# A change to a kernel

A Trainium2 kernel in Tile. Each change is traced through the code before it is run; then its result is given, and at the end why.

## The inputs

From the reference program:

~~~python
D_MODEL = 1024
BATCH = 1
SEQ = 256
DEPTH = 2
HEAD_DIM = 64
A_HEADS = 4
IDX_HEADS = 8
IDX_DIM = 64
DSA_TOPK_MAX = 256
DSA_IDX_SCALE = (IDX_HEADS ** -0.5) * (IDX_DIM ** -0.5)
B_HEADS = 4
MOBA_BLOCK = 256
MOBA_TOPK = 3
MOBA_Q_CHUNK = 64
C_HEADS = 8
Q_BLOCK = 128
D_FF = 2816
ROPE_THETA = 10000.0
RMS_EPS = 1e-6
A_WIDTH = A_HEADS * HEAD_DIM
B_WIDTH = B_HEADS * HEAD_DIM
C_WIDTH = C_HEADS * HEAD_DIM
MIX_WIDTH = A_WIDTH + B_WIDTH + C_WIDTH
IN_SIZES = (A_WIDTH, HEAD_DIM, HEAD_DIM, IDX_HEADS * IDX_DIM, IDX_DIM, IDX_HEADS,
            B_WIDTH, B_WIDTH, B_WIDTH,
            C_WIDTH, C_WIDTH, C_WIDTH, C_HEADS, C_WIDTH)
IN_WIDTH = sum(IN_SIZES)
kernel_name = "hybrid_dsa_moba_fox_macaron"
_drawn_inputs = setup_inputs
def setup_inputs(seed: int = 0) -> dict:
    key = jax.random.key(seed)
    ks = jax.random.split(key, 24)
    def w(k, shape, fan_in):
        return jax.random.normal(k, shape, jnp.float32) * (fan_in ** -0.5)
    def gain(k, shape):
        return 1.0 + 0.05 * jax.random.normal(k, shape, jnp.float32)
    return {
        "x": jax.random.normal(ks[0], (BATCH, SEQ, D_MODEL), jnp.float32),
        "ffn1_norm": gain(ks[1], (DEPTH, D_MODEL)),
        "ffn1_w_gate": w(ks[2], (DEPTH, D_MODEL, D_FF), D_MODEL),
        "ffn1_w_up": w(ks[3], (DEPTH, D_MODEL, D_FF), D_MODEL),
        "ffn1_w_down": w(ks[4], (DEPTH, D_FF, D_MODEL), D_FF),
        "mix_norm": gain(ks[5], (DEPTH, D_MODEL)),
        "w_in": w(ks[6], (DEPTH, D_MODEL, IN_WIDTH), D_MODEL),
        "forget_bias": jax.random.uniform(ks[7], (DEPTH, C_HEADS), jnp.float32, 1.0, 4.0),
        "a_q_norm": gain(ks[8], (DEPTH, HEAD_DIM)),
        "a_k_norm": gain(ks[9], (DEPTH, HEAD_DIM)),
        "b_q_norm": gain(ks[10], (DEPTH, HEAD_DIM)),
        "b_k_norm": gain(ks[11], (DEPTH, HEAD_DIM)),
        "c_q_norm": gain(ks[12], (DEPTH, HEAD_DIM)),
        "c_k_norm": gain(ks[13], (DEPTH, HEAD_DIM)),
        "w_out": w(ks[14], (DEPTH, MIX_WIDTH, D_MODEL), MIX_WIDTH),
        "ffn2_norm": gain(ks[15], (DEPTH, D_MODEL)),
        "ffn2_w_gate": w(ks[16], (DEPTH, D_MODEL, D_FF), D_MODEL),
        "ffn2_w_up": w(ks[17], (DEPTH, D_MODEL, D_FF), D_MODEL),
        "ffn2_w_down": w(ks[18], (DEPTH, D_FF, D_MODEL), D_FF),
    }
def setup_inputs(seed=0):
    import zlib
    import numpy as np
    out = dict(_drawn_inputs(seed))
    spreads = {}
    factors = {'a_q_norm': 6.051,
     'a_k_norm': 5.381,
     'b_q_norm': 6.539,
     'b_k_norm': 7.018,
     'c_q_norm': 6.051,
     'c_k_norm': 5.632}
    for name, (base, spread) in spreads.items():
        noise = np.random.default_rng([zlib.crc32(name.encode()), seed]).standard_normal(out[name].shape)
        drawn = base * np.exp(spread * noise) if base else spread * noise
        out[name] = __import__('jax').numpy.asarray(drawn.astype(out[name].dtype))
    for name, factor in factors.items():
        out[name] = (out[name] * factor).astype(out[name].dtype)
    return out
~~~

## The kernel

This version passes the check below. Parts that the changes do not touch are left out, as marked.

~~~python
import itertools
from contextlib import ExitStack
import numpy as np
import concourse.bass as bass
import concourse.tile as tile
from concourse import mybir
from concourse._compat import with_exitstack
F32 = mybir.dt.float32
F32R = mybir.dt.float32r
I32 = mybir.dt.int32
AF = mybir.ActivationFunctionType
ALU = mybir.AluOpType
AX = mybir.AxisListType
PSUM = bass.MemoryType.PSUM
P = 128
S = 256
D = 1024
KT = D // P
DFF = 2816
NF = DFF // P
DEPTH = 2
HD = 64
TOPK = 64
EPS = 1e-6
NEG = -1e30
IDX_SCALE = (8 ** -0.5) * (64 ** -0.5)
RSQRT_MAGIC = 1597463007.0 - (1 << 22) - (1 << 30)
RAW_BUFS = 5
SPLIT_BUFS = 8
HID_BUFS = 6
NC = DFF // 512
HELD = 6
OUT_TAIL = 3
AC_ORDER = """
# ... lines 35 to 39 left out
HALVES_AHEAD = 2
WARM = 6
BRIDGE = 3
B_TURN, A_ROPE, B_STEP, A_ROOT, A_TURN, SUMS_STEP, MASK_STEP = 18.5, 19.1, 20, 24, 26.8, 25.3, 28.4
CHUNKS = [
# ... lines 45 to 53 left out
OUT_ORDER = [2, 3, 0, 1, 4, 5, 6, 7]
class Weights:
    def __init__(self, tc, raw_pool, split_pool):
        self.nc = tc.nc
        self.raw_pool, self.split_pool = raw_pool, split_pool
        self.raws, self.units = [], []
        self.raw_tiles, self.split_tiles, self.srcs = {}, {}, {}
        self.left = []
        self.by_hand = 0
        self.n_dma = self.n_raw_done = self.n_split = self.n_low = self.n_used = 0
    def add_raw(self, shape, parts):
        self.raws.append((shape, parts))
        self.left.append(0)
        return len(self.raws) - 1
    def add_unit(self, raw, view, n, shape):
        self.units.append((raw, view, n, shape))
        self.left[raw] += 1
    def issue(self):
        while self.n_dma < len(self.raws) and self.n_dma < self.n_raw_done + RAW_BUFS:
            shape, parts = self.raws[self.n_dma]
            n = shape[0] * shape[1]
            t = self.raw_pool.tile([P, 2048], F32, name="raw", tag="raw")
            self.raw_tiles[self.n_dma] = t[:, :n].rearrange("p (a b) -> p a b", a=shape[0])
            if self.n_dma >= self.by_hand:
                for i in range(len(parts)):
                    self.load(self.n_dma, i)
            self.n_dma += 1
    def load(self, raw, i):
        at, src = self.raws[raw][1][i]
        self.nc.sync.dma_start(self.raw_tiles[raw][at], src)
    def pump(self, count=1, low=None):
        for _ in range(count):
            if self.n_split - self.n_used >= SPLIT_BUFS - 1:
                return
            if self.n_split < len(self.units):
                self.high()
            if self.n_low < self.n_split - (self.n_split < len(self.units)):
                self.low(low)
    def high_tiles(self):
        raw, view, n, shape = self.units[self.n_split]
        src = view(self.raw_tiles[raw])
        h = self.split_pool.tile([P, 1024], F32R, name="wh", tag="wh")
        l = self.split_pool.tile([P, 1024], F32R, name="wl", tag="wl")
        hv = h[:, :n].rearrange("p (a b) -> p a b", a=shape)
        lv = l[:, :n].rearrange("p (a b) -> p a b", a=shape)
        self.split_tiles[self.n_split] = (hv, lv)
        self.srcs[self.n_split] = src
        self.n_split += 1
        return src, hv, lv
    def high(self):
        src, hv, _ = self.high_tiles()
        self.nc.scalar.copy(hv, src)
    def low(self, engine=None):
        hv, lv = self.split_tiles[self.n_low]
        (engine or self.nc.vector).tensor_tensor(lv, self.srcs[self.n_low], hv.bitcast(F32), op=ALU.subtract)
        self.low_done()
    def low_done(self):
        del self.srcs[self.n_low]
        raw = self.units[self.n_low][0]
        self.n_low += 1
        self.left[raw] -= 1
        if self.left[raw] == 0:
            self.n_raw_done += 1
            self.issue()
    def take(self):
        while self.n_low <= self.n_used:
            self.low()
        r = self.split_tiles.pop(self.n_used)
        self.n_used += 1
        return r
@with_exitstack
def kernel_body(ctx: ExitStack, tc: tile.TileContext, x, ffn1_norm, ffn1_w_gate, ffn1_w_up, ffn1_w_down,
# ... lines 126 to 128 left out
    cp = ctx.enter_context(tc.tile_pool(name="cp", bufs=1))
    raw_pool = ctx.enter_context(tc.tile_pool(name="raw", bufs=RAW_BUFS))
    split_pool = ctx.enter_context(tc.tile_pool(name="split", bufs=SPLIT_BUFS))
    xp = ctx.enter_context(tc.tile_pool(name="xp", bufs=1))
    hp = ctx.enter_context(tc.tile_pool(name="hp", bufs=HID_BUFS))
    tp = ctx.enter_context(tc.tile_pool(name="tp", bufs=9))
    sm = ctx.enter_context(tc.tile_pool(name="sm", bufs=4))
    at = ctx.enter_context(tc.tile_pool(name="at", bufs=1))
    pp = ctx.enter_context(tc.tile_pool(name="pp", bufs=4))
    dram = ctx.enter_context(tc.tile_pool(name="dram", bufs=1, space=bass.MemoryType.DRAM))
    psum = ctx.enter_context(tc.tile_pool(name="psum", bufs=4, space=PSUM))
    ctx.enter_context(tc.manual_schedule())
    V, A, G, T = nc.vector, nc.scalar, nc.gpsimd, nc.tensor
    def bank(tag):
        return psum.tile([P, 512], F32, name="ps_" + tag, tag=tag)
    def tmp(n):
        return tp.tile([P, 512], F32, name="tmp", tag="tmp")[:, :n]
    trunk = xp.tile([P, 2, D], F32, name="trunk")
    cst = cp.tile([P, 512], F32, name="cst")
    ident = cp.tile([P, P], F32, name="ident")
    rows, more_rows = tmp(P)[:16], tmp(P)[:32]
    gT = cp.tile([P, 48], F32, name="gT")
    def load_gains(to, g, eng):
        eng.dma_start(to, g.rearrange("l (k p) -> (l k) p", p=P))
    def turn_gains():
        ps = bank("gu")
        T.transpose(ps[:, :16], rows, ident[:16, :16])
        V.tensor_copy(gT[:, 0:16], ps[:, :16])
    ones = cp.tile([P, P], F32, name="ones")
    G.memset(ones, 1.0)
    minus_half = cp.tile([P, 32], F32, name="minus_half")
# ... lines 160 to 162 left out
    def load_x(mp):
        cols = slice(256 * mp, 256 * mp + 256)
        nc.sync.dma_start(trunk[:, :, cols], x[0].rearrange("(t p) d -> p t d", p=P)[:, :, cols])
    load_x(0)
    load_gains(rows, ffn1_norm, nc.scalar)
    A.activation(tmp(P), ones, AF.Exp)
    def head_gains(l):
        gb = cp.tile([P, 6, HD], F32, name="gb", tag="gb")
        for i, g in enumerate((a_q_norm, a_k_norm, b_q_norm, b_k_norm, c_q_norm, c_k_norm)):
            nc.sync.dma_start(gb[:, i], bass.AP(tensor=g.tensor, offset=g.offset + l * HD, ap=[[0, P], [1, HD]]))
        return gb
    W = Weights(tc, raw_pool, split_pool)
    def add_ffn(wg, wu, wd, first=False):
        gsrc, usrc, dsrc = (w.rearrange("(k p) c -> p k c", p=P) for w in (wg, wu, wd))
        def units(r, us=(0, 1)):
            for i in us:
                W.add_unit(r, lambda r, i=i: r[:, 2 * i:2 * i + 2], D, 2)
        def chunk(c, hf, kind, cuts=(slice(0, 4),)):
            ks = slice(4 * hf, 4 * hf + 4)
            if c < NC:
                parts = [((gsrc if kind == "g" else usrc)[:, ks, 512 * c:512 * c + 512], 0)]
            else:
                parts = [(gsrc[:, ks, 512 * c:], 0), (usrc[:, ks, 512 * c:], 256)]
            return W.add_raw((4, 512), [(np.s_[:, k, o:o + v.shape[2]], v[:, k]) for k in cuts for v, o in parts])
        def downs(n):
            for _ in range(0, n, 2):
                k = done[0]
                done[0] += 2
                r = W.add_raw((2, D), [(np.s_[:], dsrc[:, k:k + 2, :])])
                for i in range(2):
                    W.add_unit(r, lambda r, i=i: r[:, i:i + 1, :], D, 1)
        done = [0]
        for c in range(NC):
            if first and c == 0:
                each = [slice(k, k + 1) for k in range(4)]
                r = [chunk(c, 0, kind, each) for kind in "gu"]
                for i in range(2):
                    for kind in range(2):
                        units(r[kind], (i,))
                for kind in "gu":
                    units(chunk(c, 1, kind, (slice(0, 2), slice(2, 4))))
                continue
            for hf in range(2):
                units(chunk(c, hf, "g"))
            units(chunk(c, 0, "u"))
            if c:
                downs(2 if c == NC - 1 else 4)
            units(chunk(c, 1, "u"))
        units(chunk(NC, 0, "gu"))
        downs(2)
        units(chunk(NC, 1, "gu"))
        downs(HELD)
    def add_mixer(wi, wo):
        isrc = wi.rearrange("(k p) c -> p k c", p=P)
        osrc = wo.rearrange("(k p) c -> p k c", p=P)
        for _, cols in CHUNKS:
            n = sum(c[1] for c in cols)
            for hf in range(2):
                r = W.add_raw((4, n), [(np.s_[:, :, o:o + w], isrc[:, 4 * hf:4 * hf + 4, c:c + w])
                                       for c, w, o in cols])
                for i in range(2):
                    W.add_unit(r, lambda r, i=i: r[:, 2 * i:2 * i + 2, :], 2 * n, 2)
        for j in range(0, 8, 2):
            k0 = OUT_ORDER[j]
            r = W.add_raw((2, D), [(np.s_[:], osrc[:, k0:k0 + 2, :])])
            for i in range(2):
                W.add_unit(r, lambda r, i=i: r[:, i:i + 1, :], D, 1)
    for l in range(DEPTH):
        add_ffn(ffn1_w_gate[l], ffn1_w_up[l], ffn1_w_down[l], l == 0)
        add_mixer(w_in[l], w_out[l])
        add_ffn(ffn2_w_gate[l], ffn2_w_up[l], ffn2_w_down[l])
    W.by_hand = 4
# ... lines 235 to 244 left out
    for m in range(2):
        W.load(2, m)
    load_gains(more_rows[0:16], mix_norm, nc.sync)
    load_gains(more_rows[16:32], ffn2_norm, nc.sync)
    for m in range(2):
        W.load(3, m)
    W.n_raw_done += RAW_BUFS - 4
    W.issue()
    fb = cp.tile([P, DEPTH, 8], F32, name="fb")
    def load_small():
        nc.sync.dma_start(cst, const)
        nc.sync.dma_start(fb, bass.AP(tensor=forget_bias.tensor, offset=forget_bias.offset,
                                      ap=[[0, P], [8, DEPTH], [1, 8]]))
    tri = cst[:, 0:128]
    future = cst[:, 128:256]
    cs = cst[:, 256:512].rearrange("p (t c) -> p t c", t=2)
    causal = cp.tile([P, 3 * P], F32, name="causal")
    cq = [at.tile([P, 8, HD], F32, name=f"cq{t}", tag=f"cq{t}") for t in range(2)]
    ck = [at.tile([P, 8, HD], F32, name=f"ck{t}", tag=f"ck{t}") for t in range(2)]
    va = [at.tile([P, 8, HD], F32, name=f"va{t}", tag=f"va{t}") for t in range(2)]
    vA = [at.tile([P, HD], F32, name=f"vA{t}", tag=f"vA{t}") for t in range(2)]
    vB = [at.tile([P, 4, HD], F32, name=f"vB{t}", tag=f"vB{t}") for t in range(2)]
    def mm(o, l, r, start, stop):
        T.matmul(o, l, r, start=start, stop=stop, skip_group_check=True)
    def mm3(o, lhs, rhs, start, stop):
        mm(o, lhs[0], rhs[0], start, False)
        mm(o, lhs[0], rhs[1], False, False)
        mm(o, lhs[1], rhs[0], False, stop)
    def rsqrt(dst, src, per, n, tag):
        y = sm.tile([P, 32], F32, name="y_" + tag, tag="y_" + tag, bufs=1)[:, :n]
        V.tensor_scalar(dst, src, per, EPS, op0=ALU.mult, op1=ALU.add)
        G.tensor_tensor(y, dst, minus_half[:, :n], op=ALU.pow)
        return y
    class Norm:
        def __init__(self, which, l):
            self.col = 16 * which + 8 * l
            self.x = xp.tile([P, KT, 2, S], F32R, name="xhl", tag="xhl")
            self.h, self.l = self.x[:, :, 0], self.x[:, :, 1]
            self.ss = sm.tile([P, 4], F32, name="ss4", tag="ss4")
        def high(self, m, src):
            A.activation(self.h[:, m], src, AF.Copy, scale=gT[:, self.col + m:self.col + m + 1])
        def low(self, m, src):
            V.scalar_tensor_tensor(self.l[:, m], src, gT[:, self.col + m:self.col + m + 1],
                                   self.h[:, m].bitcast(F32), op0=ALU.mult, op1=ALU.subtract)
        def turn(self, mp):
            ps = bank("acc").rearrange("p (m s) -> p m s", m=2)
            for t in range(2):
                for i in range(2):
                    T.transpose(ps[:, i, t * P:(t + 1) * P], trunk[:, t, (2 * mp + i) * P:(2 * mp + i + 1) * P], ident)
            return ps
        def half(self, c):
            ps = [self.turn(2 * c + i) for i in range(2)]
            srcs = [(4 * c + i, ps[i // 2][:, i % 2]) for i in range(4)]
            for m, src in srcs:
                self.high(m, src)
            for m, src in srcs:
                self.low(m, src)
            for t in range(2):
                self.squares(t, c)
        def squares(self, t, c):
            A.activation(tmp(512), trunk[:, t, 512 * c:512 * c + 512], AF.Square,
                         accum_out=self.ss[:, 2 * c + t:2 * c + t + 1])
        def sums(self):
            a = sm.tile([P, 2], F32, name="msq", tag="msq")
            V.tensor_tensor(a, self.ss[:, 0:2], self.ss[:, 2:4], op=ALU.add)
            self.r = rsqrt(a, a, 1.0 / D, 2, "n")
    def more_gains():
        ps = bank("acc")
        T.transpose(ps[:, :32], more_rows, ident[:32, :32])
        A.copy(gT[:, 16:48], ps[:, :32])
    def to_memory(tiles, n, name):
        sc = dram.tile([len(tiles) * P, 4, n * 32], F32, name=name, tag=name, bufs=2)
        for t, x in enumerate(tiles):
            o = tmp(n * P)
            V.transpose(o.rearrange("p (j b c) -> p b j c", j=4, b=n), x.rearrange("p (b j c) -> p b j c", b=n, j=4))
            nc.sync.dma_start(sc[t * P:(t + 1) * P], o.rearrange("p (j x) -> p j x", j=4))
        return sc
    def from_memory(sc, to, eng):
        for j in range(4):
            eng.dma_start(to[32 * j:32 * j + 32], sc[:, j].rearrange("(i r) x -> r i x", r=32))
    def tokens(o, q, hid, w, start, stop, cols=slice(0, 512)):
        t, c = q % 2, q // 2
        mm3(o, [h[:, t * P:(t + 1) * P] for h in hid], [v[:, 0, 512 * c + cols.start:512 * c + cols.stop] for v in w],
            start, stop)
    def residual(q, ps, factor, cols=slice(0, 512)):
        t, c = q % 2, q // 2
        d = trunk[:, t, 512 * c + cols.start:512 * c + cols.stop]
        V.scalar_tensor_tensor(d, ps, factor, d, op0=ALU.mult, op1=ALU.add)
        return d
    def ffn(norm, nxt, aside=None, first=False):
        hid, due, step = {}, [], [0]
        def after(n, fn):
            due.append((step[0] + n, fn))
        def stepped(pumps=2):
            step[0] += 1
            for x in [x for x in due if x[0] <= step[0]]:
                due.remove(x)
                x[1]()
            W.pump(pumps)
        def down(k):
            w = W.take()
            for q in range(4):
                tokens(acc[q], q, hid[k], w, k == 0, False)
            del hid[k]
            stepped()
        def finish(ks, early):
            ws = [(k, W.take()) for k in ks]
            dst = out[0].rearrange("(t p) d -> p t d", p=P)
            n = len(ks) - 2
            for q in range(3):
                for k, w in ws[:n]:
                    tokens(acc[q], q, hid[k], w, False, False)
                if q < len(early):
                    early[q]()
            for q in range(4):
                for c in ((0, 512),) if q < 3 else ((0, 256), (256, 512)):
                    c = slice(*c)
                    o = bank("gu")[:, :S] if c.start else acc[q][:, c]
                    if c.start:
                        residual(q, acc[q][:, c], 0.25, c)
                    for k, w in ws[n if q < 3 else 0:]:
                        tokens(o, q, hid[k], w, c.start > 0 and k == ks[0], k == ks[-1], c)
                    d = residual(q, o, 0.25, c)
                    at = 512 * (q // 2) + c.start
                    nc.sync.dma_start(dst[:, q % 2, at:at + c.stop - c.start], d)
        def part(ps, k, w, t):
            ts = slice(t * P, (t + 1) * P)
            mm3(ps[t], (norm.h[:, k, ts], norm.l[:, k, ts]), [v[:, k % 2] for v in w], k == 0, k == KT - 1)
        def unit(ps, u, between=None):
            w = W.take()
            for k in (2 * u, 2 * u + 1):
                for t in range(2):
                    part(ps, k, w, t)
                if between and k == 0:
                    between()
        def gate(ps, t, n):
            a = tmp(n)
            A.activation(a, ps[t][:, :n], AF.Tanh, scale=hr[:, t:t + 1])
            V.scalar_tensor_tensor(a, a, 1.0, ps[t][:, :n], op0=ALU.add, op1=ALU.mult)
            return a
        def up(a, u, t):
            V.scalar_tensor_tensor(a, u, r2[:, t:t + 1], a, op0=ALU.mult, op1=ALU.mult)
        def back(k0, n, sc):
            hT = at.tile([P, 8, 32 * n], F32, name="hT", tag="kT")
            from_memory(sc, hT, A)
            def split():
                for m in range(n):
                    x = hT[:, :, 32 * m:32 * m + 32]
                    hh = hp.tile([P, S], F32R, name="hh", tag="hh")
                    hl = hp.tile([P, S], F32R, name="hl", tag="hl")
                    by = lambda y: y.rearrange("p (a r) -> p a r", a=8)
                    A.copy(by(hh), x)
                    V.tensor_tensor(by(hl), x, by(hh).bitcast(F32), op=ALU.subtract)
                    hid[k0 + m] = (hh, hl)
            return split
        def opening():
            low = [W.high_tiles() for _ in range(4)]
            banks = [[bank("gu") for _ in range(2)] for _ in range(2)]
            def split(i, kk, high, E):
                src, h, l = low[i]
                high(h[:, kk], src[:, kk])
                E.tensor_tensor(l[:, kk], src[:, kk], h[:, kk].bitcast(F32), op=ALU.subtract)
            def products(i, k):
                _, h, l = low[2 * (k // 2) + i]
                for n, (x, w) in enumerate(((norm.h, h), (norm.l, h), (norm.h, l))):
                    for t in range(2):
                        mm(banks[i][t], x[:, k, t * P:(t + 1) * P], w[:, k % 2], k == 0 and n == 0, False)
            def turn(mp):
                ps = []
                for m in (2 * mp, 2 * mp + 1):
                    ps.append(bank("acc")[:, :S])
                    for t in range(2):
                        T.transpose(ps[-1][:, t * P:(t + 1) * P], trunk[:, t, m * P:(m + 1) * P], ident)
                return ps
            def parts(mp, ps):
                for i in range(2):
                    norm.high(2 * mp + i, ps[i])
                for i in range(2):
                    norm.low(2 * mp + i, ps[i])
            def squares(c):
                for t in range(2):
                    norm.squares(t, c)
# ... lines 427 to 429 left out
            for k in range(4):
                split(2 * (k // 2), k % 2, G.tensor_copy, V)
                split(2 * (k // 2) + 1, k % 2, A.copy, G)
                products(0, k)
                if k:
# ... lines 435 to 450 left out
        hr = sm.tile([P, 2], F32, name="hr", tag="hr")
        r2 = sm.tile([P, 2], F32, name="r2", tag="r2")
        def factors():
            V.tensor_scalar(hr, norm.r, 0.5, None, op0=ALU.mult)
            V.tensor_tensor(r2, norm.r, norm.r, op=ALU.mult)
        acc = None
        for c in range(NC):
            ps = g0 if first and c == 0 else [bank("gu") for _ in range(2)]
            for u in range(2 if first and c == 0 else 0, 4):
                unit(ps, u, None if c or first else lambda: norm.half(1))
                if c == 0 and u == 1:
                    norm.sums()
                if u < 3:
                    stepped()
            if c == 0:
                factors()
            a = [gate(ps, t, 512) for t in range(2)]
            stepped()
            ps = u0 if first and c == 0 else [bank("gu") for _ in range(2)]
            if first and c == 0:
                more_gains()
            for u in range(2 if first and c == 0 else 0, 4):
                unit(ps, u)
                if u < 3:
                    stepped()
                if u == 1 and c:
                    acc = acc or [bank("acc") for _ in range(4)]
                    for k in range(4 * c - 4, 4 * c - (2 if c == NC - 1 else 0)):
                        down(k)
            for t in range(2):
                up(a[t], ps[t], t)
            sc = to_memory(a, 4, "hd")
            stepped()
            def read(c=c, sc=sc):
                after(2, back(4 * c, 4, sc))
            after(2, read)
            if c == 0 and first:
                load_small()
            if c == 1 and aside:
                aside()
        ps = [bank("gu") for _ in range(2)]
        for u in range(2):
            unit(ps, u)
            stepped()
        for k in range(4 * NC - 6, 4 * NC - 4):
            down(k)
        ws = [W.take() for _ in range(2)]
        a = []
        for t in range(2):
            for k in range(4, KT):
                part(ps, k, ws[k // 2 - 2], t)
            a.append(gate(ps, t, S))
            up(a[t], ps[t][:, S:], t)
        sc = to_memory(a, 2, "hd2")
        stepped()
        stepped()
        ks = list(range(4 * NC - 4, NF))
        kept = []
        early = (lambda: kept.append(back(4 * NC, 2, sc)), lambda: kept[0]())
        return tail(acc, hid, ks, 0.25, nxt, None, early) if nxt else finish(ks, early)
    def tail(acc, rhs, ks, factor, make_norm, late=None, early=()):
        nxt = make_norm()
        ws = dict(zip(ks, [W.take() for _ in ks]))
        def part(q, some):
            for k in some:
                tokens(acc[q], q, rhs[k], ws[k], False, k == ks[-1])
        ahead = [0] * 4
        if late:
            part(0, ks[:2])
            part(1, ks[:1])
            late()
            part(1, ks[1:2])
            part(2, ks[:1])
            ahead = [2, 2, 1, 0]
        if early:
            ahead = [len(ks) - 2] * 3 + [0]
            for q in range(3):
                part(q, ks[:ahead[q]])
                if q < len(early):
                    early[q]()
        for q in range(4):
            part(q, ks[ahead[q]:])
            residual(q, acc[q], factor)
            if q == 2:
                nxt.half(0)
        W.pump()
        return nxt
    tab = at.tile([P, 4, 2, 2, HD], F32, name="tab")
    gc = at.tile([P, HD], F32, name="gc")
    gq = at.tile([P, HD], F32, name="gq")
# ... lines 541 to 553 left out
    eighth = cp.tile([P, HD], F32, name="eighth")
    G.memset(eighth, HD ** -0.5)
    def mixer(l, norm, nxt):
        side, count = [], itertools.count()
        step = [0]
        def at_step(n, fn):
            side.append((n, next(count), fn))
        def run_side():
            due = sorted(x for x in side if x[0] <= step[0])
            for x in due:
                x[2]()
            side[:] = [x for x in side if x[0] > step[0]]
        def heads(ap, n):
            return ap.rearrange("p (h d) -> p h d", h=n)
        def rope(x, ta, tb, E=G):
            n = x.shape[1]
            bc = lambda a: a[:, None, :].to_broadcast([P, n, a.shape[1]])
            b = tp.tile([P, S], F32, name="swapped", tag="swapped", bufs=2)
            b = heads(b[:, :n * HD], n)
            G.tensor_tensor(b[:, :, 0:32], x[:, :, 32:64], bc(tb[:, 0:32]), op=ALU.mult)
            G.tensor_tensor(b[:, :, 32:64], x[:, :, 0:32], bc(tb[:, 32:64]), op=ALU.mult)
            E.tensor_tensor(x, x, bc(ta), op=ALU.mult)
            E.tensor_tensor(x, x, b, op=ALU.add)
        def scale_heads(dst, x, rs):
            n = dst.shape[1]
            wide = x.to_broadcast([P, n, HD]) if x.shape[1] < n else x
            G.tensor_tensor(dst, wide, rs[:, :, None].to_broadcast([P, n, HD]), op=ALU.mult)
        def squares(ps, t, n):
            sq = tmp(64 * n)
            A.activation(sq, ps, AF.Square, scale=norm.r[:, t:t + 1])
            return heads(sq, n)
        def square_sums(ss, sq):
            V.tensor_reduce(ss, sq, axis=AX.X, op=ALU.add)
        def head_rs(ss, n, tag):
            return rsqrt(ss, ss, 1.0 / HD, n, tag)
        def minus(rs, n, tag):
            m = sm.tile([P, 32], F32, name="minus_" + tag, tag="minus_" + tag, bufs=1)[:, :n]
            G.tensor_scalar(m, rs, -1.0, None, op0=ALU.mult)
            return m
        def evac(dst, ps, t, scale=None):
            A.activation(dst, ps, AF.Copy, scale=norm.r[:, t:t + 1])
        def pairs_T(dst, xs):
            n = dst.shape[1]
            for j in range(0, n, 2):
                m = min(2, n - j)
                ps = bank("acc")
                for i in range(m):
                    for t in range(2):
                        T.transpose(ps[:, i * S + t * P:i * S + (t + 1) * P],
                                    xs[t][:, (j + i) * P:(j + i + 1) * P], ident)
                A.copy(dst[:, j:j + m], ps[:, :m * S].rearrange("p (h s) -> p h s", h=m))
        def products(bs, cols, q, k, start):
            for e, b in enumerate(bs):
                rows_ = slice(HD * e, HD * (e + 1))
                mm(b[:, cols], q[rows_], k[rows_], start, True)
        st = {}
        def post_iq(ps):
            rot = [[hp.tile([P, S], F32, name="iqr", tag="hl") for _ in range(2)] for t in range(2)]
            for t in range(2):
                for jj in range(2):
                    evac(rot[t][jj], ps[t][:, jj * S:(jj + 1) * S], t)
                    rope(heads(rot[t][jj], 4), cs[:, t, 0:64], cs[:, t, 64:128], V)
            def turn_iq(jj):
                if jj == 0:
                    st["iqT"] = at.tile([P, 4, S], F32, name="iqT", tag="kT")
                pairs_T(st["iqT"][:, 2 * jj:2 * jj + 2], [rot[t][jj] for t in range(2)])
            for jj in range(2):
                at_step(8 + jj, lambda jj=jj: turn_iq(jj))
        def post_ib(ps):
            ss = sm.tile([P, 2, 4], F32, name="ssbq", tag="ss")
            st["iw"] = at.tile([P, 2, 8], F32, name="iw", tag="iw")
            lf = at.tile([P, 2, 8], F32, name="lf", tag="lf")
            la = at.tile([P, 2, 8], F32, name="la", tag="la")
            small = [at.tile([P, 80], F32, name=f"ix{t}", tag=f"ix{t}") for t in range(2)]
            rot = [hp.tile([P, S], F32, name="bqr", tag="hl") for _ in range(2)]
            ikd = [at.tile([P, 2, HD], F32, name=f"ikd{t}", tag=f"kd{t}") for t in range(2)]
# ... lines 630 to 639 left out
            for t in range(2):
                evac(rot[t], ps[t][:, 72:328], t)
                sq.append(squares(ps[t][:, 72:328], t, 4))
                rope(heads(rot[t], 4), tab[:, 2, 0, t], tab[:, 2, 1, t])
            def bq_norm():
                for t in range(2):
                    square_sums(ss[:, t], sq[t])
                st["rb"] = minus(head_rs(ss.rearrange("p t h -> p (t h)"), 8, "bq"), 8, "b")
            at_step(10.6, bq_norm)
            def bq_turn():
                st["bqT"] = at.tile([P, 2, S], F32, name="bqT", tag="qs")
                pairs_T(st["bqT"], rot)
            at_step(B_TURN, bq_turn)
            def log_sigmoid():
                A.activation(la, lf, AF.Abs)
                A.activation(la, la, AF.Exp, scale=-1.0)
                A.activation(la, la, AF.Ln, bias=1.0)
                A.activation(small[0][:, 0:1], ones[:, 0:1], AF.Exp)
# ... lines 658 to 660 left out
            st["ikT"] = at.tile([P, 1, S], F32, name="ikT", tag="ikT")
# ... lines 662 to 680 left out
            def index_begin():
                st["score"] = [at.tile([P, P * (t + 1)], F32, name=f"score{t}", tag=f"score{t}") for t in range(2)]
                st["cmask"] = [causal[:, 0:P], causal[:, P:]]
# ... lines 684 to 686 left out
            def topk():
                m8 = [sm.tile([P, 8], F32, name="m8", tag="m8") for t in range(2)]
                for t in range(2):
                    V.max(out=m8[t], in_=st["score"][t])
                for t in range(2):
                    V.match_replace(out=st["score"][t], in_to_replace=m8[t], in_values=st["score"][t],
                                    imm_value=-3e38)
            def amask():
                am = at.tile([P, 3 * P], F32, name="amask", tag="amask")
                V.tensor_scalar(am[:, P:2 * P], st["score"][1][:, 0:P], -2e38, None, op0=ALU.is_gt)
                for t in range(2):
                    V.scalar_tensor_tensor(am[:, 2 * t * P:(2 * t + 1) * P], st["score"][t][:, t * P:(t + 1) * P],
                                           -2e38, future, op0=ALU.is_gt, op1=ALU.max)
                V.tensor_scalar(am, am, NEG, None, op0=ALU.mult)
                st["amask"] = am
# ... lines 702 to 704 left out
            def cumsum():
                b = bank("acc")
                mm(b[:, 0:16], tri, lf.rearrange("p t h -> p (t h)"), True, False)
                mm(b[:, 8:16], ones, lf[:, 0], False, True)
                st["nf"] = at.tile([P, 16], F32, name="nf", tag="nf")
                A.activation(st["nf"], b[:, 0:16], AF.Copy, scale=-1.0)
            def forget_rows():
                b = bank("acc")
                for t in range(2):
                    T.transpose(b[:8, t * P:(t + 1) * P], st["nf"][:, 8 * t:8 * t + 8], ident)
                fT = at.tile([8, 3 * P], F32, name="fT", tag="fT")
                A.copy(fT[:, 0:P], b[:8, 0:P])
                A.copy(fT[:, P:3 * P], b[:8, :S])
                st["fd"] = dram.tile([8, 3 * P], F32, name="fd", tag="fd")
                A.dma_start(st["fd"], fT)
            def mask_tiles():
                m = at.tile([P, 4, 3 * P], F32, name="fmask", tag="kT")
                g = at.tile([P, 2, 3 * P], F32, name="gmask", tag="gmask")
                st["fmask"] = [m[:, 0:2], m[:, 2:4], g]
                spread(m, 0)
                spread(g, 4)
# ... lines 726 to 728 left out
        def spread(m, h):
            rows_ = st["fd"][h:h + m.shape[1]]
            A.dma_start(m, bass.AP(tensor=rows_.tensor, offset=rows_.offset, ap=[[0, P]] + list(rows_.ap)))
        def add_causal(j):
            m = st["fmask"][j].rearrange("p h (b c) -> p h b c", b=3)[:, :, 0:3:2]
            both = causal.rearrange("p (b c) -> p b c", b=3)[:, None, 0:3:2].to_broadcast([P, 2, 2, P])
            G.tensor_tensor(m, m, both, op=ALU.add)
        def post_a(ps):
            ss = sm.tile([P, 2, 5], F32, name="ssa", tag="ss")
            rot = [hp.tile([P, S], F32, name="aqr", tag="hl") for _ in range(2)]
            ak = [at.tile([P, 1, HD], F32, name=f"ak{t}", tag=f"ak{t}") for t in range(2)]
            akd = [at.tile([P, 2, HD], F32, name=f"akd{t}", tag=f"kd{t}") for t in range(2)]
# ... lines 741 to 746 left out
            def a_rope(t):
                rope(heads(rot[t], 4), tab[:, 0, 0, t], tab[:, 0, 1, t])
                rope(ak[t], tab[:, 1, 0, t], tab[:, 1, 1, t])
            for t in range(2):
                at_step(A_ROPE + t, lambda t=t: a_rope(t))
            def a_norm():
                for t in range(2):
                    square_sums(ss[:, t], sq[t])
                rs = head_rs(ss.rearrange("p t h -> p (t h)"), 10, "a")
                for t in range(2):
                    scale_heads(akd[t], ak[t], rs[:, 5 * t + 4:5 * t + 5])
                st["ra"] = minus(rs, 10, "a")
            at_step(A_ROOT, a_norm)
            def a_turn():
                st["aqT"] = at.tile([P, 2, S], F32, name="aqT", tag="qs")
                st["akT"] = at.tile([P, 1, S], F32, name="akT", tag="ikT")
                pairs_T(st["aqT"], rot)
                pairs_T(st["akT"], [d.rearrange("p a b -> p (a b)") for d in akd])
            at_step(A_TURN, a_turn)
        def post_b(ps):
            ss = sm.tile([P, 2, 4], F32, name="ssbk", tag="ss")
            rot = [hp.tile([P, S], F32, name="bkr", tag="hl") for _ in range(2)]
# ... lines 769 to 774 left out
            def bk_norm():
                for t in range(2):
                    square_sums(ss[:, t], sq[t])
                rs = head_rs(ss.rearrange("p t h -> p (t h)"), 8, "bk")
                for t in range(2):
                    x = heads(rot[t], 4)
                    scale_heads(x, x, rs[:, 4 * t:4 * t + 4])
            def bk_turn():
                st["bkT"] = at.tile([P, 2, S], F32, name="bkT", tag="kT")
                pairs_T(st["bkT"], rot)
            at_step(14.8, bk_norm)
            at_step(B_TURN, bk_turn)
            def qk_b(kind, h):
                return st["bqT"][:, h // 2], st["bkT"][:, h // 2]
            run_heads([("B", h) for h in range(4)], qk_b, lambda: bank("acc"), lambda i, fn: at_step(B_STEP + i, fn))
        c_ss = at.tile([P, 2, 2, 8], F32, name="c_ss", tag="c_ss")
        def c_sums(i, dst, ps, when):
            sq = []
            for t in range(2):
                evac(dst[t], heads(ps[t], 8), t)
                sq.append(squares(ps[t], t, 8))
            def sums():
                for t in range(2):
                    square_sums(c_ss[:, i, t], sq[t])
            at_step(when, sums)
        def post_ck(ps):
            c_sums(0, ck, ps, 21)
        def post_cq(ps):
            c_sums(1, cq, ps, 25)
            for t in range(2):
                q = cq[t]
                G.tensor_tensor(q, q, gc[:, None, :].to_broadcast([P, 8, HD]), op=ALU.mult)
            def c_norm():
                rs = head_rs(c_ss.rearrange("p i t h -> p (i t h)"), 32, "c")
                for t in range(2):
                    for i, d in enumerate((ck, cq)):
                        x = d[t]
                        scale_heads(x, x, rs[:, 16 * i + 8 * t:16 * i + 8 * t + 8])
            at_step(25.7, c_norm)
        hr = sm.tile([P, 2], F32, name="hr", tag="hr")
        at_step(22.3, lambda: V.tensor_scalar(hr, norm.r, 0.5, None, op0=ALU.mult))
        def post_cv(ps):
            for t in range(2):
                A.activation(va[t], heads(ps[t], 8), AF.Copy, scale=hr[:, t:t + 1])
        def post_cg(ps):
            spare = xp.tile([P, 4096], F32, name="spare", tag="xhl")
            st["cT"] = spare[:, :2048].rearrange("p (h c s) -> p h c s", h=4, c=2)
            st["sg"] = spare[:, 2048:3072].rearrange("p (i m r) -> p i m r", i=8, m=4)
            st["fmask"].append(spare[:, 3072:3840].rearrange("p (h c) -> p h c", h=2))
            st["gate"] = [tmp(512) for _ in range(2)]
            for t in range(2):
                A.activation(st["gate"][t], ps[t], AF.Tanh, scale=hr[:, t:t + 1])
            spread(st["fmask"][3], 6)
            st["add"] = add_causal
        def run_heads(hs, qk, take, emit=None):
            pj, pt, op, sums, bs = {}, {}, {}, {}, {}
            def scores(i):
                kind, h = hs[i]
                if h % 2:
                    return
                q, k = qk(kind, h)
                bs[i], bs[i + 1] = take(), take()
                for cols, qs, ks in ((slice(0, P), slice(0, P), slice(0, P)),
                                     (slice(P, 3 * P), slice(P, S), slice(0, S))):
                    products((bs[i], bs[i + 1]), cols, q[:, qs], k[:, ks], cols.start == 0)
            def masks(i):
# ... lines 841 to 844 left out
                nm = sm.tile([P, 2], F32, name="nm", tag="nm")
# ... lines 846 to 853 left out
            def exps(i):
                s, nm = pj[i]
                p = pp.tile([P, 3 * P], F32, name="p", tag="p")
                sums[i] = sm.tile([P, 2], F32, name="sums", tag="ri")
                for t, c in enumerate((slice(0, P), slice(P, 3 * P))):
                    A.activation(p[:, c], s[:, c], AF.Exp, bias=nm[:, t:t + 1], scale=-1.0,
                                 accum_out=sums[i][:, t:t + 1])
                pj[i] = p
            def divide(i, act=False):
                p, r = pj[i], sums.pop(i)
                V.reciprocal(r, r)
                for t, c in enumerate((slice(0, P), slice(P, 3 * P))):
                    if act:
                        A.activation(p[:, c], p[:, c], AF.Copy, scale=r[:, t:t + 1])
                    else:
                        V.tensor_scalar(p[:, c], p[:, c], r[:, t:t + 1], None, op0=ALU.mult)
            def flip(i, copy=A.copy):
                b = take()
                for j in range(3):
                    T.transpose(b[:, j * P:(j + 1) * P], pj[i][:, j * P:(j + 1) * P], ident)
                d = pp.tile([P, 3 * P], F32, name="pT", tag="pT")
                copy(d, b[:, :3 * P])
                pt[i] = d[:, :2 * P], d[:, 2 * P:]
                del pj[i]
            def flip_pair(i):
                d = tab.rearrange("p a b t d -> p (a b t d)")[:, :6 * P]
                blocks([pj.pop(2 * i + e) for e in range(2)], 3, "pd", d.rearrange("p (i x) -> p i x", i=8))
                d = d.rearrange("p (e i b c) -> p e i b c", e=2, i=4, b=3)
                for e in range(2):
                    x = d[:, e].rearrange("p i b c -> p b i c")
                    pt[2 * i + e] = x[:, 0:2], x[:, 2]
            def values(i):
                kind, h = hs[i]
                if i % 2 == 0:
                    return
                b = op[i // 2] = take()[:, :S]
                ds = [pt.pop(i - 1), pt.pop(i)]
                for t in range(2):
                    qs = slice(t * P, S)
                    for j, d in enumerate(ds):
                        v = vA[t] if kind == "A" else (vB if kind == "B" else va)[t][:, h - 1 + j]
                        mm(b[HD * j:HD * (j + 1), qs], v, d[t], t == 0, t == 1)
            def outT(i):
# ... lines 897 to 899 left out
                if kind == "C":
                    o = pp.tile([P, S], F32, name="o", tag="o", bufs=2)
# ... lines 902 to 904 left out
                if k < 6:
                    hh = hp.tile([P, S], F32R, name="oh", tag="hh")
                    hl = hp.tile([P, S], F32R, name="ol", tag="hl")
                else:
                    both = tp.tile([P, 512], F32R, name="ohl", tag="tmp")
# ... lines 910 to 912 left out
                def low():
                    V.tensor_tensor(hl, b, hh.bitcast(F32), op=ALU.subtract)
# ... lines 915 to 917 left out
            for fn, whens in ((scores, (-0.9, -0.9, -0.1, -0.1)), (masks, (-0.2, -0.8, 1.9, 1.5)),
                              (exps, (1.65, -0.65, 2.5, 2.9)), (divide, (2.4, 2, 3.1, 4.3)),
                              (flip, (4.1, 4.7, 5.8, 5.3)), (values, (6.7, 6.7, 6.4, 6.4)), (outT, (9.7, 7.8))):
                for i, when in enumerate(whens):
                    emit(when, (lambda i=i: outT(i)()) if fn is outT else lambda fn=fn, i=i: fn(i))
        oT = {}
        posts = dict(iq=post_iq, ib=post_ib, a=post_a, b=post_b, ck=post_ck, cq=post_cq, cv=post_cv, cg=post_cg)
        for name, cols in CHUNKS:
            n = sum(c[1] for c in cols)
            ps = [bank("gu") for _ in range(2)]
            for u in range(4):
                w = W.take()
# ... lines 930 to 940 left out
                run_side()
                W.pump(2 if name == "iq" else 1)
            posts[name](ps)
        while side:
# ... lines 945 to 947 left out
        def out_halves():
            todo = [(j, 0) for j in range(HALVES_AHEAD)] + [(j, 1) for j in range(HALVES_AHEAD)]
            todo += [(j, hf) for j in range(HALVES_AHEAD, 8 - OUT_TAIL) for hf in range(2)]
            w = {}
            for j, hf in todo:
                if hf == 0:
                    w[j] = W.take()
                for q in (2 * hf, 2 * hf + 1):
                    tokens(acc[q], q, oT[OUT_ORDER[j]], w[j], j == 0, False)
                    yield
# ... lines 958 to 960 left out
        def take():
            i = given.pop(0)
            if i >= 4:
                return acc[i - 2]
            if i not in banks:
                banks[i] = bank("gu")
            return banks[i]
        def c_T(j, copy):
            b = take()
            for c, src in enumerate((cq, ck)):
                for t in range(2):
                    T.transpose(b[:, c * S + t * P:c * S + (t + 1) * P], src[t][:, 2 * j:2 * j + 2], ident)
            copy(cT[:, j], b.rearrange("p (c s) -> p c s", c=2))
        def blocks(tiles, n, name, to):
            from_memory(to_memory(tiles, n, name), to, nc.sync)
        def turn_gate(_):
            blocks(st["gate"], 4, "gd", st["sg"].rearrange("p i m r -> p i (m r)"))
        def qk_ac(kind, h):
            if kind == "A":
                return st["aqT"][:, h // 2], st["akT"][:, 0]
            return cT[:, h // 2, 0], cT[:, h // 2, 1]
        hs = [("A", h) for h in range(4)] + [("C", h) for h in range(8)]
        scores, masks, exps, divide, flip, flip_pair, values, outT = run_heads(hs, qk_ac, take)
        run = dict(q=lambda i: next(halves), w=lambda i: W.pump(), m=masks, e=exps, d=divide, D=lambda i: divide(i, True),
                   T=flip_pair, t=turn_gate,
                   s=lambda i: scores(2 * i), f=flip, F=lambda i: flip(i, V.tensor_copy),
                   g=lambda i: c_T(i, A.copy), G=lambda i: c_T(i, V.tensor_copy),
                   v=lambda i: values(2 * i + 1),
                   o=lambda i: outT(i)(), a=st["add"])
        for word in AC_ORDER:
            name, _, where = word.partition(".")
            given.extend(int(c) for c in where)
            run[name[0]](int(name[1:] or 0))
        banks.clear()
        return tail(acc, oT, OUT_ORDER[8 - OUT_TAIL:], 1.0, nxt, lambda: outT(len(hs) // 2 - 1)())
    def before_mixer(l):
        if l == 0:
            V.memset(causal[:, P:2 * P], 0.0)
            for t in range(2):
                V.tensor_scalar(causal[:, 2 * t * P:(2 * t + 1) * P], future, NEG, None, op0=ALU.mult)
        mixer_tables(l)
    warm = bank("gu")
    def warm_up(n, begin=False):
        for i in range(n):
            mm(warm[:, :P], ones, ones, begin and i == 0, i == n - 1)
# ... lines 1006 to 1008 left out
    for l in range(DEPTH):
        norm = ffn(norm, lambda: Norm(1, l), lambda: before_mixer(l), l == 0)
        norm = mixer(l, norm, lambda: Norm(2, l))
        norm = ffn(norm, (lambda: Norm(0, l + 1)) if l + 1 < DEPTH else None)
_INS = ["x", "ffn1_norm", "ffn1_w_gate", "ffn1_w_up", "ffn1_w_down", "mix_norm", "w_in", "forget_bias",
        "a_q_norm", "a_k_norm", "b_q_norm", "b_k_norm", "c_q_norm", "c_k_norm", "w_out",
        "ffn2_norm", "ffn2_w_gate", "ffn2_w_up", "ffn2_w_down"]
def _constants(np):
    inv = (1.0 / np.power(10000.0, np.arange(0, HD, 2, dtype=np.float64) / HD)).astype(np.float32)
    ang = np.arange(S, dtype=np.float32)[:, None] * inv[None, :]
    c, s = np.cos(ang), np.sin(ang)
    rot = np.concatenate([c, c, -s, s], axis=1).astype(np.float32).reshape(2, P, P)
    i = np.arange(P)
    return np.ascontiguousarray(np.concatenate(
        [i[:, None] <= i[None, :], i[None, :] > i[:, None], rot[0], rot[1]], axis=1), dtype=np.float32)
def kernel(**inputs):
# ... lines 1025 to 1029 left out
    for name in _INS + ["const"]:
        a = _constants(np) if name == "const" else np.ascontiguousarray(inputs[name])
        arrays[f"in_{name}_dram"] = a
        args.append(nc.dram_tensor(f"in_{name}_dram", a.shape, mybir.dt.from_np(a.dtype),
                                   kind="ExternalInput").ap())
    args.append(nc.dram_tensor("out_0_dram", (1, S, D), F32, kind="ExternalOutput").ap())
# ... lines 1036 to 1040 left out
~~~

## The check

Each version is built for the chip and then run in the instruction-level simulator with its race detector on. The run must end, and the outputs must be finite and agree with the reference within bounds. A version can fail by a data race, a semaphore race, a deadlock, NaN or inf, wrong values, a read of memory that it has not written, or a refusal by the build. The simulator fills memory that was never written with NaN and refuses most reads of bytes that still belong to an earlier tile. Tile gives a tile its slot at its first write; tiles of one tag take their slots in the order in which the code first writes them, while other ready work may be reordered; a deadlock over slots is found when the kernel is built.

## Change 1, to the kernel above

~~~diff
--- before.py
+++ after.py
@@ -523,6 +523,7 @@
             part(2, ks[:1])
             ahead = [2, 2, 1, 0]
         if early:
+            W.pump(2)
             ahead = [len(ks) - 2] * 3 + [0]
             for q in range(3):
                 part(q, ks[:ahead[q]])
~~~

### Trace

1. The diff has one hunk, in `tail`. Under `if early:` it adds `W.pump(2)` after `ws = dict(zip(ks, [W.take() for _ in ks]))` and before the first `part(q, ...)`. It touches the counters `n_split`, `n_low` and `n_used`, the tags `wh` and `wl` (`SPLIT_BUFS = 8`), the `raw` tiles, and the ACT and Vector queues. No PSUM bank, shape or explicit semaphore changes.

2. Who reaches it? `ffn` calls `tail(..., None, early)` whenever `nxt` is set, which is three times: ffn1 of both layers and ffn2 of layer 0. `mixer` passes `late` with an empty `early`, so it skips the line. The last ffn uses `finish`.

3. What are the counters on entry? `pump` returns once `n_split - n_used >= SPLIT_BUFS - 1`, that is 7. A normal trip takes one unit (7 to 6) and `stepped()` pumps back to 7, its second round returning at once. At the end of `ffn`, units u=0,1 and `down(14)`, `down(15)` each follow that pattern. `ws = [W.take() for _ in range(2)]` then leaves 5, the first following `stepped()` restores 7, and the second does nothing. So 7 split units are untaken at entry to `tail`.

4. `ks` is `range(16, 22)`, six units, matching `HELD`. Call the count after the takes `n_used = U`. The held units U-6..U-1 are the weights for k=16..21. `n_split = U+1`, and unit U is split high and awaits its low, so `n_low = U`. The eight slots hold U-7..U, and U-7 is the second of the two `ws` units of the last gate/up chunk.

5. Are raw tiles present for more highs? Units U and U+1 share one raw and U+2 starts the next. `issue` keeps five raws from `n_raw_done`, and all raws through unit U-1 are finished, so both lookups succeed. The lows also stay one unit behind the highs. Raw supply is not a fault.

6. First round of the new pump: difference 1, so `high()` makes unit U+1. It takes the slot of U-7, whose last readers are the `part(ps, k, ws[...], t)` matmuls already issued, before the hd2 write. Those need only norm and weights. The low of U follows on Vector. This round closes.

7. Second round: difference 2, still below 7. `high()` makes U+2, and `self.nc.scalar.copy(hv, src)` is the first write of its `wh` tile. Eight slots back is U-6, the weight for k=16. Has anything read U-6? Its low has, but no matmul: `take()` issues none, and every matmul that reads it is a later `part(q, ...)`. The last one is at q=3, because `ahead = [len(ks) - 2] * 3 + [0]` gives q=3 nothing early. The ACT copy must therefore wait for the q=3, k=16 matmuls.

8. Can those matmuls be reached? In TensorE's order, q=0..2 for k=16..19 come first and need only existing `hid`. Next comes `part(0, ks[4:])` with k=20,21, reading `rhs[20]` and `rhs[21]`. They are made by `early[0]`, which calls `back(20, 2, sc)` and loads through `from_memory(sc, hT, A)`, and by `early[1]`, whose split does `A.copy(by(hh), x)`. All of these ACT instructions are coded after the added pump. The Trainium skill's TensorE page says matmuls stay in program order and ACT is strict FIFO.

9. The cycle is: ACT's copy of U+2 waits for TensorE q=3, k=16. TensorE waits at q=0, k=20 for `hh`. `hh` and its load into `hT` sit behind the blocked copy on ACT. Could a scheduler move the copy later? The body enters `tc.manual_schedule()`, and the code pins its own order, with pumps placed by hand, so an escape by reordering is unlikely though not excluded.

10. Does the original pump contradict the count? The existing `W.pump()` stands after the q loop and adds only U+1, in the slot of U-7. At that point k=16 has also been read by q=3. This agrees with step 7: one pump would fit in the early position, two do not.

11. Could the startup make the difference smaller at the first tail? `opening` and lines around it are partly left out. Saturation gains up to one unit per `stepped()`, and many steps run before the tail. Even a lower value fails to hold for the later layers, which start long after.

12. Weighing: no stale read or race is expected, since slot release is tracked; the same tracking makes the wait impossible to satisfy. The operands of the added copies and subtracts are the usual ones. The forecast is a deadlock over the `wh` slot of the k=16 weight, met in the first ffn tail and probably found when the kernel is built. The remaining doubt is whether the builder may reorder ACT.

Verdict before the run: it deadlocks (chance of passing: 5 in 100).

### Result

The version deadlocked.

~~~text
DeadlockException: Deadlock detected!
Tile wh_1539 (needed by I-1541, InstTensorCopy from kernel.py::105) is waiting for a slot of tag 'wh' (without tag= or offset=, a tile's tag is its name) of pool 'split' (bufs=8); all of that tag's slots are held by wh_1385, wh_1405, wh_1426, wh_1445, wh_1477, wh_1523, wh_1527, wh_1535.
Tile raw_1702 (needed by I-1703, InstDMACopy from kernel.py::83) is waiting for a slot of tag 'raw' (without tag= or offset=, a tile's tag is its name) of pool 'raw' (bufs=5); all of that tag's slots are held by raw_1389, raw_1430, raw_1481, raw_1531, raw_1543.
If the tiles on a line above must be live at the same time, raise bufs= for their tag or give some of them another tag.
  line 1037, in kernel: with tile.TileContext(nc) as tc:
~~~

## Trying a fix

Steps 7 to 9 found it: `wh_1539` is the added second round's unit, and the first of the eight holders, `wh_1385`, is the k=16 weight, which the q=3 matmuls have still to read. The `raw_1702` line follows from that blocked copy. One early round fits; the closing `W.pump()` supplies the next unit.

~~~diff
--- before.py
+++ after.py
@@ -524,5 +524,5 @@
             ahead = [2, 2, 1, 0]
         if early:
-            W.pump(2)
+            W.pump()
             ahead = [len(ks) - 2] * 3 + [0]
             for q in range(3):
~~~

The early round now takes only the slot of the already read U-7. The closing pump writes U+2 after q=3's k=16 reads are coded, so every slot wait points to earlier work. The split runs one unit further ahead into the mixer, and the next raw load is issued sooner; its wait is for a coded low. A lower count at entry, through left-out startup lines, would change neither argument. Chance of passing: 93 in 100.

The patched version passed the check.

The run passed, so one early round fits where two did not, and the closing `W.pump()` may stay after it. It was not run on a chip. The patch cures the fault by removing the wait that could not end. It gives up half of the change: the second unit is split only after the q loop, by the closing pump. The forecast's remark on a lower count at entry rests on left-out startup lines, which the run does not test.

## Why change 1 failed

The rule comes from the code and the message: a `wh` slot is freed here by its tile's last reader, while `take()` frees no slot. `tc.manual_schedule()` keeps ACT's instructions and TensorE's matmuls in the order in which the code has them. Before the change the single pump of `tail` took only the slot of U-7, which had been read. Every later pump, which needs the slot of a held weight, came after the q loop, where every read of the held weights was already coded.

On a chip. The build stops while the instructions are being ordered, so no program exists and nothing reaches a chip.

On a chip. The build stops while the instructions are being ordered, so no program exists and nothing reaches a chip.

The trace in hindsight. The verdict was right. Step 7 decided it, and steps 8 and 9 close the cycle through ACT; all three hold. Steps 3 and 4, seven units at entry and six held for k=16 to 21, agree with the eight holders in the message.

Step 11 rested on left-out lines of `opening` and on the expectation that the counter saturates; the full set of slots bears out the count for the tail that failed. The doubt in steps 9 and 12, whether the builder may move the ACT copy later, is settled: no reordering saved the build. Step 10's claim that one pump fits in the early position agrees with the patched version, which passed.

To carry over. When a prefetch is moved ahead of the reads of tiles already taken, count slots by last read and not by the take counter. Then check whether any of those reads needs a result queued behind the prefetch on the same engine.
